# A change to a kernel

A Trainium2 kernel in Tile. Each change is traced through the code before it is run; then its result is given, and at the end why.

## The inputs

From the reference program:

~~~python
D_MODEL = 2048
BATCH = 1
SEQ = 128
DEPTH = 2
DEC_BATCH = 1
DEC_SEQ = 128
PAST_LEN = 128
GRID_W = 64
H_RET = 8
DK_RET = 128
DV_RET = 128
D_RET = H_RET * DV_RET
H_ATT = 8
H_KV = 2
G_ATT = H_ATT // H_KV
DH_ATT = 128
D_ATT = H_ATT * DH_ATT
D_MIX = D_RET + D_ATT
D_IN = 2 * H_RET * DK_RET + 2 * H_RET * DV_RET + H_ATT * DH_ATT + 2 * H_KV * DH_ATT
WINDOW = 128
BLOCK = 128
D_FF = 5632
CONV_W = 3
N_MOD = 6
ROPE_BASE = 10000.0
EPS = 1e-6
NEG_INF = -1e30
kernel_name = "hybrid_retention_swa_prefix_dit_step"
_drawn_inputs = setup_inputs
def setup_inputs(seed: int = 0) -> dict:
    key = jax.random.key(seed)
    ks = jax.random.split(key, 20)
    f32 = jnp.float32
    nrm = lambda k, shape, s: jax.random.normal(k, shape, f32) * s
    base_decay = jnp.log1p(-(2.0 ** (-5.0 - jnp.arange(H_RET, dtype=f32))))
    return {
        "x_prompt": nrm(ks[0], (BATCH, SEQ, D_MODEL), 1.0),
        "x_sample": nrm(ks[1], (DEC_BATCH, DEC_SEQ, D_MODEL), 1.0),
        "cache_k": nrm(ks[2], (DEC_BATCH, DEPTH, H_KV, PAST_LEN, DH_ATT), 1.0),
        "cache_v": nrm(ks[3], (DEC_BATCH, DEPTH, H_KV, PAST_LEN, DH_ATT), 1.0),
        "state_ret": nrm(ks[4], (DEC_BATCH, DEPTH, 2, H_RET, DK_RET, DV_RET), 0.1),
        "c": nrm(ks[5], (DEC_BATCH, D_MODEL), 1.0),
        "c_ctx": nrm(ks[6], (D_MODEL,), 1.0),
        "w_mod": nrm(ks[7], (DEPTH, D_MODEL, N_MOD * D_MODEL), 0.5 * D_MODEL ** -0.5),
        "b_mod": nrm(ks[8], (DEPTH, N_MOD * D_MODEL), 0.02),
        "w_in": nrm(ks[9], (DEPTH, D_MODEL, D_IN), D_MODEL ** -0.5),
        "w_out": nrm(ks[10], (DEPTH, D_MIX, D_MODEL), D_MIX ** -0.5),
        "ret_log_decay": base_decay * (1.0 + nrm(ks[11], (DEPTH, 2, H_RET), 0.05)),
        "ret_gn": 1.0 + nrm(ks[12], (DEPTH, D_RET), 0.02),
        "att_sink": nrm(ks[13], (DEPTH, H_ATT), 0.5),
        "w_up": nrm(ks[14], (DEPTH, D_MODEL, 2 * D_FF), D_MODEL ** -0.5),
        "conv_w": nrm(ks[15], (DEPTH, CONV_W, 2 * D_FF), CONV_W ** -0.5),
        "conv_b": nrm(ks[16], (DEPTH, 2 * D_FF), 0.02),
        "w_down": nrm(ks[17], (DEPTH, D_FF, D_MODEL), D_FF ** -0.5),
        "final_gain": 1.0 + nrm(ks[18], (D_MODEL,), 0.02),
    }
def setup_inputs(seed=0):
    import zlib
    import numpy as np
    out = dict(_drawn_inputs(seed))
    spreads = {}
    factors = {'cache_k': 2.903,
     'state_ret': 2.98,
     'ret_gn': 8.0,
     'att_sink': 8.0,
     'conv_b': 7.386,
     'final_gain': 2.843}
    for name, (base, spread) in spreads.items():
        noise = np.random.default_rng([zlib.crc32(name.encode()), seed]).standard_normal(out[name].shape)
        drawn = base * np.exp(spread * noise) if base else spread * noise
        out[name] = __import__('jax').numpy.asarray(drawn.astype(out[name].dtype))
    for name, factor in factors.items():
        out[name] = (out[name] * factor).astype(out[name].dtype)
    return out
~~~

## The kernel

This version passes the check below. Parts that the changes do not touch are left out, as marked.

~~~python
from collections import deque
from contextlib import ExitStack
import concourse.bass as bass
import concourse.tile as tile
from concourse import mybir
from concourse._compat import with_exitstack
F32 = mybir.dt.float32
F32R = mybir.dt.float32r
AF = mybir.ActivationFunctionType
ALU = mybir.AluOpType
AX = mybir.AxisListType
P = 128
D = 2048
KC = D // P
DEPTH = 2
NH = 8
FF = 5632
FC = FF // P
EPS = 1e-6
SCALE = 128 ** -0.5
PIECE = 8
UNIT = 32
LOOK = 3
RAWB = 3
THIRDS = ((0, 16), (16, 16), (32, 12))
_C = {}
_n = 0
for _name, _w in (("ident", 128), ("perm", 128), ("cos", 128), ("sin", 128), ("diff", 128), ("sel", 2),
                  ("idx", 4), ("cc", 2 * KC), ("bmod", DEPTH * 96), ("convw", DEPTH * 3 * 2 * FC),
                  ("convb", DEPTH * 2 * FC), ("gn", DEPTH * NH), ("gain", KC), ("sink", DEPTH * NH),
                  ("lgd", DEPTH * 2 * NH)):
# ... lines 32 to 104 stand in the diff
        for (a, x), (b, y) in zip(knots, knots[1:]):
# ... lines 106 to 143 stand in the diff
    events.append(("norm2", None))
    loads, where = [], {}
    def need(key):
        if key not in where:
            where[key] = len(loads)
# ... lines 149 to 165 stand in the diff
    ps_d = ctx.enter_context(tc.tile_pool(name="ps_d", bufs=1, space=bass.MemoryType.PSUM))
# ... lines 167 to 173 stand in the diff
    mhalf = one.tile([P, 2], F32, name="mhalf")
    ssq = one.tile([P, 256], F32, name="ssq")
    rb = one.tile([P, 256], F32, name="rb")
    KT = one.tile([P, 2, 3, P], F32, name="KT")
    vtok = one.tile([P, 3, 2, P], F32, name="vtok")
    Dt = one.tile([P, NH, P], F32, name="Dt")
    dec = one.tile([P, 4, NH], F32, name="dec")
    def C(name, lo=0, n=None):
        o, w = _C[name]
        n = w - lo if n is None else n
        return cst[:, o + lo:o + lo + n]
    ident = C("ident")
    def aux():
        return ps_x.tile([P, 512], F32, tag="x", name="aux")
    modT = {}
    raw, consumed, nload = {}, [0] * len(loads), [0]
    def pump():
        while nload[0] < len(loads):
            i = nload[0]
            if len(raw) >= RAWB:
                return
            key = loads[i]
            t = wp.tile([P, UNIT * P], F32, tag="raw", name="raw")
            if key[0] == "main":
                u = units[key[1]]
                n = u["n"] * P
# ... lines 200 to 207 stand in the diff
        consumed[where[key]] = 1
# ... lines 209 to 246 stand in the diff
        while side:
            try:
                next(side[0])
# ... lines 250 to 259 stand in the diff
        while nsplit[0] < min(n, len(pieces)):
            j = nsplit[0]
            p = pieces[j]
            key = ("main", p["u"])
            r = raw[key][:, p["a"] * P:(p["a"] + PIECE) * P]
            hi = sp_.tile([P, PIECE * P], F32R, tag="hi", name="hi")
            lo = sp_.tile([P, PIECE * P], F32R, tag="lo", name="lo")
            nc.scalar.copy(hi, r)
            nc.vector.tensor_tensor(lo, r, hi.bitcast(F32), op=ALU.subtract)
            hi_t[j], lo_t[j] = hi, lo
            if p["lastp"]:
                done(key)
            nsplit[0] += 1
    def square(kc, first):
# ... lines 274 to 280 left out
    def norm1():
        ps = aux()
        for s in range(2):
            nc.tensor.matmul(ps[:, s:s + 1], ssq[:, P * s:P * s + P], mean, start=True, stop=True)
        ms = tp.tile([P, 2], F32, tag="ms", name="ms")
        nc.vector.tensor_scalar_add(ms, ps[:, 0:2], EPS)
        rs = tp.tile([P, 2], F32, tag="rs", name="rs")
        nc.gpsimd.tensor_tensor(rs, ms, mhalf, op=ALU.pow)
        dg = tp.tile([P, 256], F32, tag="t1", name="dg", bufs=4)
        for s in range(2):
            nc.vector.tensor_scalar_mul(dg[:, P * s:P * s + P], ident, rs[:, s:s + 1])
        diag[0] = dg
    def norm2():
# ... lines 294 to 311 stand in the diff
                nc.vector.scalar_tensor_tensor(hT[:, kc, 256 + P * s:384 + P * s], u[:, a], sh,
                                               hT[:, kc, a].bitcast(F32), op0=ALU.add, op1=ALU.subtract)
# ... lines 314 to 344 stand in the diff
        nc.vector.tensor_tensor(out if out is not None else t, ps[:, 0:256], t, op=ALU.add)
        return t
# ... lines 347 to 365 stand in the diff
            v = 2 if kind == "out" else 5
            for s in range(2):
                a = slice(P * s, P * s + P)
                nc.vector.scalar_tensor_tensor(xT[:, nt, a], t[:, a], modT[l][:, v, nt, s:s + 1], xT[:, nt, a],
# ... lines 370 to 375 stand in the diff
        for k in range(2):
            f = c + k * FC
            src = r[:, 2 * i + k, :].rearrange("p (s t) -> p s t", s=2)
            t = cv[:, k, :, :]
            w = [C("convw", (l * 3 + j) * 2 * FC + f, 1) for j in range(3)]
            nc.scalar.activation(t, src, AF.Identity, bias=C("convb", l * 2 * FC + f, 1), scale=w[1])
            nc.vector.scalar_tensor_tensor(t[:, :, 1:P], src[:, :, 0:P - 1], w[0], t[:, :, 1:P],
                                           op0=ALU.mult, op1=ALU.add)
            nc.vector.scalar_tensor_tensor(t[:, :, 0:P - 1], src[:, :, 1:P], w[2], t[:, :, 0:P - 1],
                                           op0=ALU.mult, op1=ALU.add)
            o.append(t.rearrange("p s t -> p (s t)"))
        nc.scalar.activation(o[0], o[0], AF.Silu)
# ... lines 388 to 398 stand in the diff
            nc.vector.tensor_scalar_mul(dec[:, 2 + d, :], lg, C("idx", 2 + d, 1))
        nc.scalar.activation(dec, dec, AF.Exp)
        nc.vector.tensor_scalar_mul(dec[:, 2:4, :], dec[:, 2:4, :], SCALE)
        yield
        for h in range(NH):
            t = tp.tile([P, 256], F32, tag="t1", name="dtmp", bufs=4)[:, 0:P]
            nc.vector.tensor_scalar(Dt[:, h, :], C("diff"), 0.0, C("lgd", 2 * l * NH + h, 1), op0=ALU.max,
                                    op1=ALU.mult)
# ... lines 407 to 414 stand in the diff
    def rope(dst, src, n):
        ps = aux()
        v = ps[:, 0:n * P].rearrange("p (n t) -> p n t", n=n)
        nc.tensor.matmul(v, C("perm"), src, start=True, stop=True)
        t = tp.tile([P, 4, P], F32, tag="t2", name="rt", bufs=3)[:, 0:n, :]
        nc.vector.tensor_tensor(t, v, C("sin").unsqueeze(1).to_broadcast([P, n, P]), op=ALU.mult)
# ... lines 421 to 426 stand in the diff
        rope(KT[:, :, 1, :], r[:, 0:2, P:256], 2)
        nc.scalar.copy(KT[:, :, 0, :], r[:, 0:2, 0:P])
        ps = aux()
        for s in range(2):
            for k in range(2):
# ... lines 432 to 443 stand in the diff
            for i, h in enumerate(heads):
                rhs = KT[:, g, 0, :] if s == 0 else KT[:, g, 1:3, :]
# ... lines 446 to 452 stand in the diff
            nc.vector.scalar_tensor_tensor(mx, mx, SCALE, sink, op0=ALU.mult, op1=ALU.max)
            nc.vector.tensor_tensor(es, sink, mx, op=ALU.subtract)
            nc.vector.tensor_scalar_mul(nm, mx, -1.0)
            pr = tp.tile([P, 512], F32, tag="t2", name="pr", bufs=3)
            pv = pr.rearrange("p (h k) -> p h k", h=nh)
            nc.scalar.activation(es, es, AF.Exp)
            for i in range(nh):
                nc.scalar.activation(pv[:, i, :], sv[:, i, :], AF.Exp, bias=nm[:, i:i + 1], scale=SCALE,
                                     accum_out=sm[:, i:i + 1])
# ... lines 462 to 492 stand in the diff
        for s in range(2):
            a = slice(P * s, P * s + P)
            nc.tensor.matmul(ps[:, a], k[:, a], q[:, a], start=True, stop=True)
            nc.tensor.transpose(ps[:, 256 + P * s:384 + P * s], v[:, a], ident)
        ra = tp.tile([P, 4, P], F32, tag="t2", name="ra", bufs=3)
        st, vt = ra[:, 0:2, :], ra[:, 2:4, :]
        nc.vector.scalar_tensor_tensor(st, ps[:, 0:256].rearrange("p (s t) -> p s t", s=2), SCALE,
                                       Dt[:, h, :].unsqueeze(1).to_broadcast([P, 2, P]), op0=ALU.mult, op1=ALU.mult)
        nc.scalar.copy(vt, ps[:, 256:512].rearrange("p (s t) -> p s t", s=2))
        ps2 = aux()
        nc.tensor.transpose(ps2[:, 0:P], k[:, 0:P], ident)
        rk = tp.tile([P, 4, P], F32, tag="t2", name="rk", bufs=3)
        kt, vd = rk[:, 0, :], rk[:, 1:3, :]
        nc.scalar.copy(kt, ps2[:, 0:P])
# ... lines 507 to 510 left out
        ps = aux()
# ... lines 512 to 515 left out
        o, kv = ro[:, 0:2, :], ro[:, 2:4, :]
# ... lines 517 to 522 left out
        nc.scalar.copy(kv, ps2[:, 0:256].rearrange("p (s t) -> p s t", s=2))
        nc.scalar.dma_start(io["new_state"][l, h], kv)
        bs = tp.tile([P, 2, 6], F32, tag="bs", name="bs")
        ag = tp.tile([P, 2, 2], F32, tag="ag", name="ag")
        rs = tp.tile([P, 2], F32, tag="grs", name="grs")
# ... lines 528 to 531 left out
        nc.vector.tensor_scalar_add(rs, ag[:, :, 1], EPS)
        nc.gpsimd.tensor_tensor(rs, rs, mhalf, op=ALU.pow)
        yield
# ... lines 535 to 540 stand in the diff
        yf = tp.tile([P, 256], F32, tag="t1", name="ry", bufs=4)
# ... lines 542 to 555 stand in the diff
        nc.gpsimd.memset(mhalf, -0.5)
# ... lines 557 to 581 stand in the diff
            nc.vector.scalar_tensor_tensor(t, t, C("gain", kc, 1), rb, op0=ALU.mult, op1=ALU.mult)
            if kc % 4 == 3:
                eng = nc.sync if kc % 8 == 3 else nc.scalar
                eng.dma_start(io["yT"][:, kc - 3:kc + 1, :], xT[:, kc - 3:kc + 1, :])
def layout(inputs):
    import numpy as np
# ... lines 588 to 612 stand in the diff
    arrays["cache_kT"] = np.ascontiguousarray(a["cache_k"][0].transpose(0, 3, 1, 2))
    arrays["cache_v"] = np.ascontiguousarray(a["cache_v"][0].transpose(0, 2, 1, 3))
    arrays["state"] = np.ascontiguousarray(a["state_ret"][0].transpose(0, 2, 3, 1, 4))
    cst = np.zeros((P, NCST), f)
    def put(name, v):
        o, w = _C[name]
        cst[:, o:o + w] = np.asarray(v, f).reshape(P, w)
    i = np.arange(P)
    put("ident", np.eye(P))
    j = i % 64
    perm = np.zeros((P, P))
# ... lines 624 to 652 left out
def kernel(**inputs):
# ... lines 654 to 657 left out
    arrays = {f"in_{k}": v for k, v in layout(inputs).items()}
    io = {}
    for k, v in arrays.items():
        io[k[3:]] = nc.dram_tensor(k, v.shape, mybir.dt.from_np(v.dtype), kind="ExternalInput").ap()
    for k, s in OUTS.items():
        io[k] = nc.dram_tensor(f"out_{k}", s, F32, kind="ExternalOutput").ap()
# ... lines 664 to 668 left out
    nk = res["new_kT"].transpose(0, 2, 3, 1)[None]
    nv = res["new_vT"].transpose(0, 2, 3, 1)[None]
    ns = res["new_state"].transpose(0, 3, 1, 2, 4)[None]
    out = (y[None, :P], y[None, P:], nk, nv, ns)
    return tuple(np.ascontiguousarray(o) for o in out)
~~~

## The check

Each version is built for the chip and then run in the instruction-level simulator with its race detector on. The run must end, and the outputs must be finite and agree with the reference within bounds. A version can fail by a data race, a semaphore race, a deadlock, NaN or inf, wrong values, a read of memory that it has not written, or a refusal by the build. The simulator fills memory that was never written with NaN and refuses most reads of bytes that still belong to an earlier tile. Tile gives a tile its slot at its first write; tiles of one tag take their slots in the order in which the code first writes them, while other ready work may be reordered; a deadlock over slots is found when the kernel is built.

## Change 1, to the kernel above

~~~diff
--- before.py
+++ after.py
@@ -32,73 +32,89 @@
     _C[_name] = (_n, _w)
     _n += _w
 NCST = _n
-def build_groups():
-    groups = []
-    def add(kind, l, ns, kcs, first, **kw):
-        nk = len(kcs)
-        major = nk - 4 if first else nk - 8
+WIDE = 8
+WNAME = {"kv": "w_in", "q": "w_in", "ret": "w_in", "out": "w_out", "up": "w_up", "down": "w_down"}
+def build_work():
+    groups, items = [], []
+    def add(kind, l, ns, kcs, **kw):
+        groups.append(dict(kind=kind, l=l, ns=ns, kcs=kcs, key=f"{WNAME[kind]}{l}", parts=1, **kw))
+        return len(groups) - 1
+    def item(gi, kcs, part=0, major=0):
         order = [(i, kc) for kc in kcs[:major] for i in range(4)]
         order += [(i, kc) for i in range(4) for kc in kcs[major:]]
-        groups.append(dict(kind=kind, l=l, ns=ns, kcs=kcs, order=order, **kw))
+        items.append(dict(g=gi, order=order, part=part))
+    def duo(ga, gb):
+        order = [(i, kc) for kc in full[:12] for i in range(8)]
+        order += [(i + k, kc) for i in range(0, 8, 2) for k in range(2) for kc in full[12:]]
+        items.append(dict(g=ga, gb=gb, order=order, part=0))
     full = list(range(KC))
+    mix = list(range(8, 16)) + list(range(8))
     for l in range(DEPTH):
-        add("kv", l, [40, 41, 42, 43], full, True)
-        add("q", l, [32, 33, 34, 35], full, False, g=0)
-        add("q", l, [36, 37, 38, 39], full, False, g=1)
-        for h in range(NH):
-            add("ret", l, [h, 8 + h, 16 + h, 24 + h], full, False, h=h)
-        mix = list(range(8, 16)) + list(range(8))
+        heads = [add("kv", l, [40, 41, 42, 43], full)]
+        heads += [add("q", l, [32 + 4 * g + i for i in range(4)], full, g=g) for g in range(2)]
+        heads += [add("ret", l, [h, 8 + h, 16 + h, 24 + h], full, h=h) for h in range(NH)]
+        if l == 0:
+            for q in range(3):
+                for gi in heads[:WIDE]:
+                    groups[gi]["parts"] = 4
+                    item(gi, full[4 * q:4 * q + 4], q)
+            for i in (0, 1, 2, 8, 3, 4, 9, 5, 6, 7, 10):
+                item(heads[i], full[12:] if i < WIDE else full, 3 if i < WIDE else 0)
+        else:
+            duo(heads[0], heads[1])
+            for gi in heads[2:]:
+                item(gi, full)
         for j in range(4):
-            add("out", l, [4 * j + i for i in range(4)], mix, j == 0)
+            item(add("out", l, [4 * j + i for i in range(4)], mix), mix, major=12 if j == 0 else 0)
         for t, (c0, nc_) in enumerate(THIRDS):
             for c in range(c0, c0 + nc_, 2):
-                add("up", l, [c, FC + c, c + 1, FC + c + 1], full, t == 0 and c == c0, c=c, c0=c0)
+                gi = add("up", l, [c, FC + c, c + 1, FC + c + 1], full, c=c, c0=c0)
+                if c == 2:
+                    duo(gi - 1, gi)
+                elif c > 2:
+                    item(gi, full)
+            kcs = list(range(nc_))
             for j in range(4):
-                add("down", l, [4 * j + i for i in range(4)], list(range(nc_)), j == 0, c0=c0,
-                    last=(t == len(THIRDS) - 1))
-    return groups
-WNAME = {"kv": "w_in", "q": "w_in", "ret": "w_in", "out": "w_out", "up": "w_up", "down": "w_down"}
-def build_units(groups):
-    units, length = [], {}
-    for gi, g in enumerate(groups):
-        key = f"{WNAME[g['kind']]}{g['l']}"
-        for a in range(0, len(g["order"]), UNIT):
-            n = min(UNIT, len(g["order"]) - a)
-            units.append(dict(g=gi, a=a, n=n, key=key, off=length.get(key, 0)))
-            length[key] = length.get(key, 0) + n
-    return units, length
+                gi = add("down", l, [4 * j + i for i in range(4)], kcs, c0=c0, last=t == len(THIRDS) - 1)
+                item(gi, kcs, major=nc_ - 4 if j == 0 else 0)
+    pieces, units, length = [], [], {}
+    for it in items:
+        g = groups[it["g"]]
+        key = g["key"]
+        for a in range(0, len(it["order"]), PIECE):
+            if not units or units[-1]["key"] != key or units[-1]["n"] == UNIT:
+                if units:
+                    pieces[-1]["lastp"] = True
+                units.append(dict(key=key, n=0, off=length.get(key, 0), tiles=[]))
+            u = units[-1]
+            tiles = it["order"][a:a + PIECE]
+            pieces.append(dict(u=len(units) - 1, a=u["n"], it=it, first=a == 0, tiles=tiles, lastp=False))
+            base = g.get("c0", 0) if g["kind"] == "down" else 0
+            ns = g["ns"] + (groups[it["gb"]]["ns"] if "gb" in it else [])
+            u["tiles"] += [(base + kc, ns[n]) for n, kc in tiles]
+            u["n"] += PIECE
+            length[key] = length.get(key, 0) + PIECE
+    pieces[-1]["lastp"] = True
+    return groups, items, pieces, units, length
+MU = KC * KC // UNIT
 MODSEQ = [(0, 2), (0, 3), (0, 4), (0, 5), (1, 0), (1, 1), (1, 2), (1, 3), (1, 4), (1, 5)]
 @with_exitstack
 def body(ctx: ExitStack, tc: tile.TileContext, io):
     nc = tc.nc
-    groups = build_groups()
-    units, _ = build_units(groups)
-    pieces = []
-    for ui, u in enumerate(units):
-        for a in range(0, u["n"], PIECE):
-            pieces.append(dict(u=ui, a=a, g=u["g"], o=u["a"] + a, lastp=a + PIECE >= u["n"]))
+    groups, items, pieces, units, _ = build_work()
+    events = []
+    mods = [(l, v, u) for l, v in MODSEQ for u in range(MU)]
+    issued = [0]
     gstart = {}
     for j, p in enumerate(pieces):
-        gstart.setdefault(p["g"], j)
-    events = []
-    mods = [(l, v, b, h) for l, v in MODSEQ for b in range(4) for h in range(2)]
-    issued = [0]
-    glast = {}
-    for gi, g in enumerate(groups):
-        glast[(g["kind"], g["l"])] = gi
-    def first_group(kind, l):
-        return min(gi for gi, g in enumerate(groups) if g["kind"] == kind and g["l"] == l)
+        g = groups[p["it"]["g"]]
+        gstart.setdefault((g["kind"], g["l"]), j)
     def mod_event():
         if issued[0] < len(mods):
             events.append(("mod", mods[issued[0]]))
             issued[0] += 1
-    knots = [(8, 0)]
-    knots.append((gstart[first_group("up", 0)] - 1, 24))
-    knots.append((gstart[first_group("down", 0)] - 8, 32))
-    knots.append((gstart[first_group("kv", 1)] - 8, 51))
-    knots.append((gstart[first_group("out", 1)] - 8, 60))
-    knots.append((gstart[first_group("up", 1)] - 8, 72))
-    knots.append((gstart[first_group("down", 1)] - 8, 80))
+    knots = [(16 * 3, 0), (gstart["up", 0] - 1, 3 * MU), (gstart["down", 0] - 8, 4 * MU),
+             (gstart["kv", 1] - 8, 7 * MU), (gstart["up", 1] - 8, 9 * MU), (gstart["down", 1] - 8, 10 * MU)]
     def quota(j):
         if j <= knots[0][0]:
             return 0
@@ -106,38 +122,52 @@
             if j <= b:
                 return x + (y - x) * (j - a) // (b - a)
         return knots[-1][1]
-    for gi, g in enumerate(groups):
-        j0 = gstart[gi]
-        npc = len(g["order"]) // PIECE
-        if gi == 0:
-            for b in range(4):
-                for v in (1, 0):
-                    for h in range(2):
-                        events.append(("mod", (0, v, b, h)))
-                    if b == 0 and v == 1:
-                        events.append(("presplit", LOOK))
-                events.append(("side", None))
-                events.append(("h", (0, 0, range(4 * b, 4 * b + 4))))
-                events.append(("piece", j0 + 2 * b))
-                events.append(("piece", j0 + 2 * b + 1))
-            continue
-        start = g["kind"] in ("kv", "up") and gi == first_group(g["kind"], g["l"])
-        if start:
-            w = 0 if g["kind"] == "kv" else 1
-            mod_event()
+    def startup(b, i):
+        for h in range(MU // 8):
+            events.append(("mod0", (0, 1 - i // 2, b, MU // 8 * (i % 2) + h)))
+    for i in range(4):
+        startup(0, i)
+        if i == 2:
             events.append(("norm1", None))
-            mod_event()
+            events.append(("presplit", LOOK))
+    events.append(("norm2", None))
+    events.append(("fin", None))
+    events.append(("h", (0, 0, range(0, 4))))
+    events.append(("tables", 0))
+    nq = 2 * WIDE
+    for j, p in enumerate(pieces):
+        g = groups[p["it"]["g"]]
+        kind, l = g["kind"], g["l"]
+        if "gb" in p["it"] and p["first"]:
+            w = 0 if kind == "kv" else 1
+            start = j
+            for _ in range(MU // 8):
+                mod_event()
+            events.append(("norm1", None))
+            for _ in range(MU // 8):
+                mod_event()
             events.append(("norm2", None))
-            mod_event()
-            events.append(("h", (g["l"], w, range(0, 4))))
-        for j in range(j0, j0 + npc):
-            events.append(("piece", j))
-            k = 4 + 2 * (j - j0)
-            if start and k < KC:
-                events.append(("h", (g["l"], w, range(k, k + 2))))
-            if not start:
-                while issued[0] < quota(j):
-                    mod_event()
+            for k in range(2):
+                events.append(("h", (l, w, range(k, k + 1))))
+            chunks = deque(range(2, KC))
+        hs = []
+        if "gb" in p["it"]:
+            for _ in range(2 if (j - start) % 3 == 2 else 1):
+                if chunks:
+                    hs.append(chunks.popleft())
+            hs = (l, w, hs)
+        events.append(("piece", (j, hs)))
+        if j < 3 * nq:
+            q, i = divmod(j, nq)
+            if i in (0, 4, 7, 10):
+                startup(q + 1, (0, 4, 7, 10).index(i))
+            if i == 11:
+                events.append(("fin", None))
+            if i >= 11 and i < 15:
+                events.append(("h", (0, 0, range(4 * q + i - 7, 4 * q + i - 6))))
+        elif not hs:
+            while issued[0] < quota(j):
+                mod_event()
     while issued[0] < len(mods):
         mod_event()
     events.append(("norm1", None))
@@ -149,17 +179,17 @@
             loads.append(key)
     sp = 0
     for ev, arg in events:
-        if ev == "mod":
-            need(("mod", arg))
+        if ev in ("mod", "mod0"):
+            need((ev, arg))
         elif ev in ("presplit", "piece"):
-            upto = min(arg + LOOK + 1 if ev == "piece" else arg, len(pieces))
+            upto = min(arg[0] + LOOK + 1 if ev == "piece" else arg, len(pieces))
             while sp < upto:
                 need(("main", pieces[sp]["u"]))
                 sp += 1
     one = ctx.enter_context(tc.tile_pool(name="one", bufs=1))
     wp = ctx.enter_context(tc.tile_pool(name="wp", bufs=RAWB))
     sp_ = ctx.enter_context(tc.tile_pool(name="split", bufs=LOOK + 1))
-    gp = ctx.enter_context(tc.tile_pool(name="grp", bufs=3))
+    gp = ctx.enter_context(tc.tile_pool(name="grp", bufs=11))
     tp = ctx.enter_context(tc.tile_pool(name="tmp", bufs=1))
     ps_m = ctx.enter_context(tc.tile_pool(name="ps_m", bufs=5, space=bass.MemoryType.PSUM))
     ps_x = ctx.enter_context(tc.tile_pool(name="ps_x", bufs=2, space=bass.MemoryType.PSUM))
@@ -167,7 +197,6 @@
     cst = one.tile([P, NCST], F32, name="cst")
     xT = one.tile([P, KC, 256], F32, name="xT")
     hT = one.tile([P, KC, 512], F32R, name="hT")
-    yT = one.tile([P, KC, 512], F32R, name="yT")
     sc = one.tile([P, 2 * KC + 30], F32, name="sc")
     ones = one.tile([P, P], F32, name="ones")
     mean = one.tile([P, 1], F32, name="mean")
@@ -200,8 +229,10 @@
                 src = io[u["key"]][u["off"] * P * P:(u["off"] + u["n"]) * P * P]
                 nc.sync.dma_start(t[:, :n], src.rearrange("(p f) -> p f", p=P))
             else:
-                l, v, b, h = key[1]
-                nc.sync.dma_start(t, io["w_mod"][l, v, b, h])
+                src = io["w_" + key[0]]
+                for i in key[1]:
+                    src = src[i]
+                nc.sync.dma_start(t, src)
             raw[key] = t
             nload[0] += 1
     def done(key):
@@ -209,38 +240,67 @@
         del raw[key]
         pump()
     md = [None]
-    def emit_mod(l, v, b, h):
-        key = ("mod", (l, v, b, h))
+    def new_mod(l):
+        if l not in modT:
+            modT[l] = one.tile([P, 6, KC, 2], F32, tag="modT", name="modT", bufs=2)
+        md[0] = ps_d.tile([P, 512], F32, name="md")
+    def close_mod(fin):
+        mod_fin()
+        ev = tp.tile([P, 512], F32, tag="mev", name="mev")
+        nc.scalar.copy(ev, md[0])
+        pend.append((fin, ev))
+    def emit_mod0(v, b, h):
+        key = ("mod0", (0, v, b, h))
         t = raw[key]
-        if l not in modT:
-            modT[l] = gp.tile([P, 6, KC, 2], F32, tag="modT", name="modT", bufs=2)
         if h == 0:
-            md[0] = ps_d.tile([P, 512], F32, name="md")
-        for i in range(8):
-            kc = 8 * h + i
+            new_mod(0)
+        nk = 4 * KC // MU
+        for i in range(nk):
+            kc = nk * h + i
             j = kc % 4
             nc.tensor.matmul(md[0][32 * j:32 * j + 32, :], sc[:, 2 * kc:2 * kc + 32], t[:, 512 * i:512 * i + 512],
                              start=kc < 4, stop=kc >= 12)
         done(key)
-        if h == 1:
-            mod_fin()
-            ev = tp.tile([P, 512], F32, tag="mev", name="mev")
-            nc.scalar.copy(ev, md[0])
-            pend.append((l, v, b, ev))
+        def fin(ps):
+            dst = modT[0][:, v, 4 * b:4 * b + 4, :]
+            nc.vector.tensor_reduce(dst, ps.rearrange("p (c j s) -> p c s j", c=4, j=4)[:, :, 0:2, :], axis=AX.X,
+                                    op=ALU.add)
+            bias = C("bmod", v * KC + 4 * b, 4)
+            nc.vector.tensor_tensor(dst, dst, bias.unsqueeze(2).to_broadcast([P, 4, 2]), op=ALU.add)
+            if v == 1:
+                nc.vector.tensor_scalar_add(dst, dst, 1.0)
+        if h == MU // 4 - 1:
+            close_mod(fin)
+    def emit_mod(l, v, u):
+        key = ("mod", (l, v, u))
+        t = raw[key]
+        if u == 0:
+            new_mod(l)
+        nk = KC // MU
+        for i in range(nk):
+            kc = nk * u + i
+            for j in range(4):
+                nc.tensor.matmul(md[0][32 * j:32 * j + 32, :], sc[:, 2 * kc:2 * kc + 32],
+                                 t[:, 2048 * i + 512 * j:2048 * i + 512 * j + 512], start=kc == 0, stop=kc == KC - 1)
+        done(key)
+        def fin(ps):
+            dst = modT[l][:, v, :, :].rearrange("p (j c) s -> p c j s", j=4)
+            bias = C("bmod", l * 96 + v * KC, KC).rearrange("p (j c) -> p c j", j=4)
+            nc.vector.tensor_tensor(dst, ps.rearrange("p (c j s) -> p c j s", c=4, j=4)[:, :, :, 0:2],
+                                    bias.unsqueeze(3).to_broadcast([P, 4, 4, 2]), op=ALU.add)
+            if v in (1, 4):
+                nc.vector.tensor_scalar_add(modT[l][:, v, :, :], modT[l][:, v, :, :], 1.0)
+        if u == MU - 1:
+            close_mod(fin)
     pend = []
     def mod_fin():
         if not pend:
             return
-        l, v, b, ev = pend.pop()
+        fin, ev = pend.pop()
         ps = aux()
         for i in range(4):
-            nc.tensor.matmul(ps[:, 2 * i:2 * i + 2], ev[:, P * i:P * i + P], C("sel"), start=True, stop=True)
-        dst = modT[l][:, v, 4 * b:4 * b + 4, :]
-        bias = C("bmod", l * 96 + v * KC + 4 * b, 4)
-        nc.vector.tensor_tensor(dst, ps[:, 0:8].rearrange("p (c s) -> p c s", s=2),
-                                bias.unsqueeze(2).to_broadcast([P, 4, 2]), op=ALU.add)
-        if v in (1, 4):
-            nc.vector.tensor_scalar_add(dst, dst, 1.0)
+            nc.tensor.transpose(ps[:, P * i:P * i + P], ev[:, P * i:P * i + P], ident)
+        fin(ps)
     side = deque()
     def step_side():
         mod_fin()
@@ -250,10 +310,6 @@
                 return
             except StopIteration:
                 side.popleft()
-    def flush_side():
-        mod_fin()
-        while side:
-            step_side()
     hi_t, lo_t = {}, {}
     nsplit = [0]
     def split_upto(n):
@@ -294,18 +350,24 @@
         ps = aux()
         nc.tensor.matmul(ps[:, 0:256], ones, diag[0], start=True, stop=True)
         nc.scalar.copy(rb, ps[:, 0:256])
-    def emit_h(l, w, kcs):
+    def emit_h(l, w, kcs, between=None):
         m = modT[l]
+        us = []
         for kc in kcs:
             u = tp.tile([P, 256], F32, tag="t1", name="hu", bufs=4)
+            us.append(u)
             for s in range(2):
                 a = slice(P * s, P * s + P)
                 nc.vector.scalar_tensor_tensor(u[:, a], xT[:, kc, a], m[:, 3 * w + 1, kc, s:s + 1], rb[:, a],
                                                op0=ALU.mult, op1=ALU.mult)
+        if between:
+            between()
+        for kc, u in zip(kcs, us):
             for s in range(2):
                 a = slice(P * s, P * s + P)
                 sh = m[:, 3 * w, kc, s:s + 1]
                 nc.scalar.activation(hT[:, kc, a], u[:, a], AF.Identity, bias=sh)
+        for kc, u in zip(kcs, us):
             for s in range(2):
                 a = slice(P * s, P * s + P)
                 sh = m[:, 3 * w, kc, s:s + 1]
@@ -314,31 +376,110 @@
     cur = {}
     def emit_piece(j):
         p = pieces[j]
-        gi = p["g"]
+        it = p["it"]
+        gi = it["g"]
         g = groups[gi]
-        src = yT if g["kind"] in ("out", "down") else hT
-        if p["o"] == 0:
+        if g["parts"] > 1:
+            wide_piece(j, p, gi, g)
+            return
+        if "gb" in it:
+            duo_piece(j, p, it)
+            return
+        if p["first"]:
             cur.clear()
             cur["ps"] = [ps_m.tile([P, 512], F32, tag="m", name="acc") for _ in range(4)]
             cur["n"] = [0] * 4
-        nk = len(g["kcs"])
+        nk = len(it["order"]) // 4
         fin = []
-        for i in range(PIECE):
-            n, kc = g["order"][p["o"] + i]
+        for i, (n, kc) in enumerate(p["tiles"]):
             ps = cur["ps"][n]
             first = cur["n"][n] == 0
             cur["n"][n] += 1
             last = cur["n"][n] == nk
-            nc.tensor.matmul(ps, hi_t[j][:, P * i:P * i + P], src[:, kc, :], start=first, stop=False,
-                             skip_group_check=True)
-            nc.tensor.matmul(ps[:, 0:256], lo_t[j][:, P * i:P * i + P], src[:, kc, 0:256], start=False, stop=last,
+            src = Y(kc) if g["kind"] in ("out", "down") else hT[:, kc, :]
+            nc.tensor.matmul(ps, hi_t[j][:, P * i:P * i + P], src, start=first, stop=False, skip_group_check=True)
+            nc.tensor.matmul(ps[:, 0:256], lo_t[j][:, P * i:P * i + P], src[:, 0:256], start=False, stop=last,
                              skip_group_check=True)
             if last:
                 fin.append(n)
+            if i == PIECE // 2 - 1 and len(side) > 1:
+                step_side()
         del hi_t[j], lo_t[j]
+        todo = list(later)
+        later.clear()
         for n in fin:
             evac(gi, g, n, cur["ps"][n])
+        for t in todo:
+            ffn_pair(*t)
+    def wide_piece(j, p, gi, g):
+        n0, part = p["tiles"][0][0], p["it"]["part"]
+        ps = ps_m.tile([P, 512], F32, tag="m", name="acc")
+        for i, (n, kc) in enumerate(p["tiles"]):
+            out = ps[:, 256 * (n - n0):256 * (n - n0) + 256]
+            k = kc % 4
+            triple(out, j, i, hT[:, kc, :], k == 0, k == 3)
+            if i == PIECE // 2 - 1 and len(side) > 1:
+                step_side()
+        del hi_t[j], lo_t[j]
+        if part == 0:
+            if n0 == 0:
+                grp[gi] = gp.tile([P, 4, 256], F32, tag="g4", name="grp")
+            nc.scalar.copy(grp[gi][:, n0:n0 + 2, :], ps.rearrange("p (n t) -> p n t", n=2))
+        else:
+            r = grp[gi][:, n0:n0 + 2, :]
+            nc.vector.tensor_tensor(r, ps.rearrange("p (n t) -> p n t", n=2), r, op=ALU.add)
+        if part == g["parts"] - 1 and n0 == 2:
+            start_task(gi, g)
+    def triple(out, j, i, src, first, last):
+        hi, lo = (t[j][:, P * i:P * i + P] for t in (hi_t, lo_t))
+        nc.tensor.matmul(out, hi, src[:, 0:256], start=first, stop=False, skip_group_check=True)
+        nc.tensor.matmul(out, hi, src[:, 256:512], start=False, stop=False, skip_group_check=True)
+        nc.tensor.matmul(out, lo, src[:, 0:256], start=False, stop=last, skip_group_check=True)
+    def duo_piece(j, p, it):
+        if p["first"]:
+            cur.clear()
+            cur["ps"] = [ps_m.tile([P, 512], F32, tag="m", name="acc") for _ in range(4)]
+        for i, (n, kc) in enumerate(p["tiles"]):
+            out = cur["ps"][n // 2][:, 256 * (n % 2):256 * (n % 2) + 256]
+            triple(out, j, i, hT[:, kc, :], kc == 0 and n % 2 == 0, kc == KC - 1)
+        del hi_t[j], lo_t[j]
+        todo = list(later)
+        later.clear()
+        n, kc = p["tiles"][-1]
+        if kc == KC - 1:
+            gi = it["gb"] if n >= 4 else it["g"]
+            n = n % 4 - 1
+            if n == 0:
+                grp[gi] = gp.tile([P, 4, 256], F32, tag="g4", name="grp")
+            ps = cur["ps"][p["tiles"][-1][0] // 2]
+            nc.scalar.copy(grp[gi][:, n:n + 2, :], ps.rearrange("p (n t) -> p n t", n=2))
+            after(gi, groups[gi], n + 1)
+        for t in todo:
+            ffn_pair(*t)
+    def after(gi, g, n):
+        if g["kind"] == "up":
+            if n % 2 == 1:
+                c = g["c"] + n // 2
+                later.append((g["l"], grp[gi], n // 2, c, c - g["c0"]))
+            if n == 3:
+                del grp[gi]
+        elif n == 3:
+            start_task(gi, g)
+    def start_task(gi, g):
+        kind, l, r = g["kind"], g["l"], grp.pop(gi)
+        if kind == "kv":
+            side.append(kv_task(l, r))
+        elif kind == "q":
+            side.append(q_task(l, g["g"], r))
+        elif kind == "ret":
+            side.append(ret_task(l, g["h"], r))
+    ytile = {}
+    def Y(kc, new=False):
+        if new and kc // 2 not in ytile:
+            ytile[kc // 2] = gp.tile([P, 2, 512], F32R, tag="g4", name="ypair")
+        return ytile[kc // 2][:, kc % 2, :]
     grp = {}
+    later = []
     def add_halves(out, ps):
         t = tp.tile([P, 256], F32, tag="t1", name="tb", bufs=4)
         nc.scalar.copy(t, ps[:, 256:512])
@@ -347,19 +488,11 @@
     def evac(gi, g, n, ps):
         kind, l = g["kind"], g["l"]
         if kind in ("kv", "q", "ret", "up"):
-            if n == 0:
-                grp[0] = gp.tile([P, 4, 256], F32, tag="grp", name="grp")
-            r = grp[0]
+            if gi not in grp:
+                grp[gi] = gp.tile([P, 4, 256], F32, tag="g4", name="grp")
+            r = grp[gi]
             add_halves(r[:, n, :], ps)
-            if kind == "up" and n % 2 == 1:
-                ffn_pair(l, r, n // 2, g["c"] + n // 2, g["c"] + n // 2 - g["c0"])
-            if n == 3:
-                if kind == "kv":
-                    side.append(kv_task(l, r))
-                elif kind == "q":
-                    side.append(q_task(l, g["g"], r))
-                elif kind == "ret":
-                    side.append(ret_task(l, g["h"], r))
+            after(gi, g, n)
         else:
             t = add_halves(None, ps)
             nt = g["ns"][n]
@@ -370,6 +503,10 @@
                                                op0=ALU.mult, op1=ALU.add)
             if kind == "out" or g["last"]:
                 square(nt, nt == 0)
+            if nt == KC - 1:
+                ytile.clear()
+            if nt == 0 and kind == "down" and g["last"] and l + 1 < DEPTH:
+                side.append(layer_tables(l + 1))
     def ffn_pair(l, r, i, c, ca):
         o = []
         cv = tp.tile([P, 2, 2, P], F32, tag="t2", name="cv", bufs=3)
@@ -388,11 +525,10 @@
         nc.vector.tensor_tensor(o[1], o[0], o[1], op=ALU.mult)
         split_act(ca, o[1])
     def split_act(kc, src):
-        nc.scalar.copy(yT[:, kc, 0:256], src)
-        nc.vector.tensor_tensor(yT[:, kc, 256:512], src, yT[:, kc, 0:256].bitcast(F32), op=ALU.subtract)
+        y = Y(kc, True)
+        nc.scalar.copy(y[:, 0:256], src)
+        nc.vector.tensor_tensor(y[:, 256:512], src, y[:, 0:256].bitcast(F32), op=ALU.subtract)
     def layer_tables(l):
-        nc.scalar.dma_start(KT[:, :, 2, :], io["cache_kT"][l])
-        nc.scalar.dma_start(vtok[:, 2, :, :], io["cache_v"][l])
         for d in range(2):
             lg = C("lgd", (2 * l + d) * NH, NH)
             nc.vector.tensor_scalar_mul(dec[:, d, :], lg, C("idx", d, 1))
@@ -407,8 +543,7 @@
             nc.vector.tensor_scalar(t, C("diff"), 0.0, C("lgd", (2 * l + 1) * NH + h, 1), op0=ALU.min,
                                     op1=ALU.mult)
             nc.vector.tensor_tensor(Dt[:, h, :], Dt[:, h, :], t, op=ALU.subtract)
-            if h % 4 == 3:
-                yield
+            yield
         nc.scalar.activation(Dt, Dt, AF.Exp)
         nc.vector.tensor_tensor(Dt, Dt, ident.unsqueeze(1).to_broadcast([P, NH, P]), op=ALU.add)
         yield
@@ -421,6 +556,8 @@
         nc.vector.tensor_tensor(dst, src, C("cos").unsqueeze(1).to_broadcast([P, n, P]), op=ALU.mult)
         nc.vector.tensor_tensor(dst, dst, t, op=ALU.add)
     def kv_task(l, r):
+        nc.scalar.dma_start(KT[:, :, 2, :], io["cache_kT"][l])
+        nc.scalar.dma_start(vtok[:, 2, :, :], io["cache_v"][l])
         yield
         nc.scalar.dma_start(io["new_kT"][l], r[:, 0:2, 0:P])
         nc.scalar.dma_start(io["new_vT"][l], r[:, 2:4, 0:P])
@@ -432,12 +569,14 @@
                 nc.tensor.transpose(ps[:, (2 * s + k) * P:(2 * s + k + 1) * P], r[:, 2 + k, P * s:P * s + P], ident)
         nc.scalar.copy(vtok[:, 0:2, :, :], ps.rearrange("p (s k d) -> p s k d", s=2, k=2))
         yield
-        yield from layer_tables(l)
     def q_task(l, g, r):
         yield
         rope(r[:, :, P:256], r[:, :, P:256], 4)
         yield
-        for s, heads in ((0, range(4)), (1, range(2)), (1, range(2, 4))):
+        batches = ((0, range(4)), (1, range(2)), (1, range(2, 4)))
+        prs = {}
+        def scores(j):
+            s, heads = batches[j]
             nh = len(heads)
             nb = 4 // nh
             ps = aux()
@@ -446,7 +585,7 @@
                 nc.tensor.matmul(ps[:, i * nb * P:(i + 1) * nb * P], r[:, h, P * s:P * s + P], rhs,
                                  start=True, stop=True)
             sv = ps.rearrange("p (h k) -> p h k", h=nh)
-            st = tp.tile([P, 5, 4], F32, tag="st", name="st")
+            st = tp.tile([P, 5, 4], F32, tag="st", name="st", bufs=2)
             mx, es, sm, rc, nm = (st[:, i, 0:nh] for i in range(5))
             sink = C("sink", l * NH + 4 * g + heads[0], nh)
             nc.vector.tensor_reduce(mx, sv, axis=AX.X, op=ALU.max)
@@ -462,31 +601,50 @@
             nc.vector.tensor_tensor(sm, sm, es, op=ALU.add)
             nc.vector.reciprocal(rc, sm)
             nc.vector.tensor_tensor(pv, pv, rc.unsqueeze(2).to_broadcast([P, nh, nb * P]), op=ALU.mult)
-            yield
+            prs[j] = pr
+        def flip(j):
+            pr = prs.pop(j)
             ps = aux()
             for i in range(4):
                 nc.tensor.transpose(ps[:, P * i:P * i + P], pr[:, P * i:P * i + P], ident)
             pt = tp.tile([P, 512], F32, tag="t2", name="pt", bufs=3)
             nc.scalar.copy(pt, ps)
-            yield
+            prs[j, "t"] = pt
+        def mix(j):
+            s, heads = batches[j]
+            nh = len(heads)
+            nb = 4 // nh
             ps = aux()
             o = ps[:, 0:nh * P].rearrange("p (h t) -> p h t", h=nh)
-            ptv = pt.rearrange("p (h b t) -> p h b t", h=nh, b=nb)
+            ptv = prs.pop((j, "t")).rearrange("p (h b t) -> p h b t", h=nh, b=nb)
             for b in range(nb):
                 nc.tensor.matmul(o, vtok[:, s + b, g, :], ptv[:, :, b, :], start=b == 0, stop=b == nb - 1)
-            c = 8 + 4 * g + heads[0]
-            hi = yT[:, c:c + nh, P * s:P * s + P]
-            nc.scalar.copy(hi, o)
-            nc.vector.tensor_tensor(yT[:, c:c + nh, 256 + P * s:384 + P * s], o, hi.bitcast(F32), op=ALU.subtract)
+            for i in range(0, nh, 2):
+                c = 8 + 4 * g + heads[i]
+                Y(c, True)
+                yt = ytile[c // 2]
+                hi = yt[:, :, P * s:P * s + P]
+                nc.scalar.copy(hi, o[:, i:i + 2, :])
+                nc.vector.tensor_tensor(yt[:, :, 256 + P * s:384 + P * s], o[:, i:i + 2, :], hi.bitcast(F32),
+                                        op=ALU.subtract)
+        for f, j in ((scores, 0), (scores, 1), (flip, 0), (mix, 0), (scores, 2), (flip, 1), (mix, 1), (None, 0),
+                     (flip, 2), (mix, 2)):
+            if f:
+                f(j)
             yield
     s0 = {}
-    def load_s0(l, h):
+    horder = []
+    for it in items:
+        g = groups[it["g"]]
+        if g["kind"] == "ret" and it["part"] == g["parts"] - 1:
+            horder.append((g["l"], g["h"]))
+    def load_s0(i):
+        if i >= len(horder):
+            return
+        l, h = horder[i]
         s0[l, h] = gp.tile([P, 2, P], F32, tag="s0", name="s0", bufs=2)
         nc.scalar.dma_start(s0[l, h], io["state"][l, h])
     def ret_task(l, h, r):
-        if h == 0:
-            load_s0(l, 0)
-            load_s0(l, 1)
         yield
         q, k, v = (r[:, i, :] for i in range(3))
         ps = aux()
@@ -535,6 +693,7 @@
         for s in range(2):
             nc.vector.tensor_scalar(o[:, s, :], o[:, s, :], ag[:, s, 0:1], rs[:, s:s + 1], op0=ALU.subtract,
                                     op1=ALU.mult)
+        yield
         ps = aux()
         for s in range(2):
             nc.tensor.transpose(ps[:, P * s:P * s + P], o[:, s, :], ident)
@@ -542,14 +701,13 @@
         nc.vector.scalar_tensor_tensor(yf, ps[:, 0:256], C("gn", l * NH + h, 1), r[:, 3, :], op0=ALU.mult,
                                        op1=ALU.mult)
         split_act(h, yf)
-        if h + 2 < NH:
-            load_s0(l, h + 2)
+        load_s0(horder.index((l, h)) + 2)
         yield
     with tc.manual_schedule():
         nc.scalar.dma_start(cst, io["cst"])
         pump()
-        for i in range(4):
-            nc.scalar.dma_start(xT[:, 4 * i:4 * i + 4, :], io["xT"][:, 4 * i:4 * i + 4, :])
+        for i in range(2):
+            nc.scalar.dma_start(xT[:, 8 * i:8 * i + 8, :], io["xT"][:, 8 * i:8 * i + 8, :])
         nc.gpsimd.memset(sc, 0.0)
         nc.gpsimd.memset(ones, 1.0)
         nc.gpsimd.memset(mean, 1.0 / D)
@@ -557,25 +715,33 @@
         nc.scalar.activation(sc[:, 0:2 * KC], C("cc"), AF.Silu)
         for kc in range(KC):
             square(kc, kc == 0)
-        norm1()
-        norm2()
+        load_s0(0)
+        load_s0(1)
         for ev, arg in events:
             if ev == "mod":
                 emit_mod(*arg)
+            elif ev == "mod0":
+                emit_mod0(*arg[1:])
             elif ev == "presplit":
                 split_upto(arg)
-            elif ev == "side":
-                flush_side()
+            elif ev == "fin":
+                mod_fin()
             elif ev == "norm1":
-                flush_side()
+                mod_fin()
                 norm1()
             elif ev == "norm2":
                 norm2()
+            elif ev == "tables":
+                side.append(layer_tables(arg))
             elif ev == "h":
                 emit_h(*arg)
             else:
-                split_upto(arg + LOOK + 1)
-                emit_piece(arg)
+                j, hs = arg
+                if hs:
+                    emit_h(*hs, between=lambda: split_upto(j + LOOK + 1))
+                else:
+                    split_upto(j + LOOK + 1)
+                emit_piece(j)
                 step_side()
         for kc in range(KC):
             t = xT[:, kc, :]
@@ -588,25 +754,21 @@
     a = {k: np.asarray(v) for k, v in inputs.items()}
     f = np.float32
     arrays = {}
-    groups = build_groups()
-    units, length = build_units(groups)
+    groups, _, _, units, length = build_work()
     for key, n in length.items():
         arrays[key] = np.empty(n * P * P, f)
     tiled = {}
     for u in units:
-        g = groups[u["g"]]
-        name = WNAME[g["kind"]]
-        if u["key"] not in tiled:
-            w = a[name][g["l"]]
-            tiled[u["key"]] = w.reshape(w.shape[0] // P, P, w.shape[1] // P, P)
-        base = g["c0"] if g["kind"] == "down" else 0
-        od = g["order"][u["a"]:u["a"] + u["n"]]
-        ks = [base + kc for _, kc in od]
-        ns = [g["ns"][n] for n, _ in od]
-        t = tiled[u["key"]][ks, :, ns, :]
-        arrays[u["key"]][u["off"] * P * P:(u["off"] + u["n"]) * P * P] = t.transpose(1, 0, 2).reshape(-1)
-    wm = a["w_mod"].reshape(DEPTH, 2, 8, P, 6, 4, 512)
-    arrays["w_mod"] = np.ascontiguousarray(wm.transpose(0, 4, 5, 1, 3, 2, 6)).reshape(DEPTH, 6, 4, 2, P, 4096)
+        key = u["key"]
+        if key not in tiled:
+            w = a[key[:-1]][int(key[-1])]
+            tiled[key] = w.reshape(w.shape[0] // P, P, w.shape[1] // P, P)
+        t = tiled[key][[k for k, _ in u["tiles"]], :, [n for _, n in u["tiles"]], :]
+        arrays[key][u["off"] * P * P:(u["off"] + u["n"]) * P * P] = t.transpose(1, 0, 2).reshape(-1)
+    wm = a["w_mod"][:1, :, :2 * D].reshape(1, MU // 4, 4 * KC // MU, P, 2, 4, 512)
+    arrays["w_mod0"] = np.ascontiguousarray(wm.transpose(0, 4, 5, 1, 3, 2, 6)).reshape(1, 2, 4, MU // 4, P, UNIT * P)
+    wm = a["w_mod"].reshape(DEPTH, MU, KC // MU, P, 6, D)
+    arrays["w_mod"] = np.ascontiguousarray(wm.transpose(0, 4, 1, 3, 2, 5)).reshape(DEPTH, 6, MU, P, UNIT * P)
     xp = a["x_prompt"].reshape(P, KC, P).transpose(2, 1, 0)
     xs = a["x_sample"].reshape(P, KC, P).transpose(2, 1, 0)
     arrays["xT"] = np.ascontiguousarray(np.concatenate([xp, xs], axis=2))
~~~

### Trace

1. Inventory, in diff order.
- `build_work` replaces `build_groups` and `build_units`: new item order, quarter items (`parts` 4), `duo` items, units packed across items.
- Events: `mod0` start-up, `knots`, per-piece `hs` chunks, `fin`, `tables`; no `flush_side`.
- `gp` goes to bufs=11; `yT` goes; tag "g4" holds group tiles and Y pairs; modT moves to `one`.
- Modulation: `emit_mod0`, `emit_mod`, transposes in `mod_fin`.
- `emit_h` reordered with `between`; `wide_piece`, `triple`, `duo_piece`, `later`, `Y`.
- Tables and cache loads moved; `q_task` pipelined with `st` bufs=2; s0 follows `horder`; extra yield in `ret_task`; `layout` rewritten.

2. Work order in layer 0. A quarter item has 4x4=16 tiles, so 2 pieces; 3 quarters x 8 groups give pieces 0-47. Then kv 48-49, q0 50-51, q1 52-53, h5 54-61, h0 62-63, h1 64-65, h6 66-73, h2 74-75, h3 76-77, h4 78-79, h7 80-87, out from 88, up from 120.

3. hT before its reads. `range(0, 4)` precedes piece 0. For q=0, i=11..14 gives kc 4..7, ahead of piece 16; q=2 gives 12..15 ahead of 48. Each needs modT block b=q+1: `startup` runs after i=0,4,7,10, `close_mod` fires at h==1 and the `mod_fin` in `step_side` at the end of piece i=11 drains it. Duo: kc 0,1 first, then chunk 2 before its piece 0, two chunks every third piece. Piece k (k<12) reads kc=k, and the 14 chunks are out by piece 10, before kc 12..15 at piece 12. Once they run out `hs` is `(l, w, [])`, still truthy, so `between` still splits. Holds.

4. PSUM bits in duo. `kc == 0 and n % 2 == 0` sets start for n=0, clearing the whole bank. n=1 starts with False at columns 256:512. The Trainium skill's PSUM page says a matmul without first_mm overwrites where the bit is clear, and the clear covers the full 2 KiB bank. n=0 then continues at kc=1 with its bits set. No later start touches the bank. In `wide_piece` n0+1 starts with True, but n0 has finished all four kc by then, and only bits are cleared, not data. Correct.

5. Duo evacuation. The tail order makes each piece (i, 12..15),(i+1, 12..15); the last tile has n=1,3,5,7 and kc=15. `n % 4 - 1` gives 0,2,0,2, and `gb` serves n>=4. In pieces 0..11 the last kc is at most 11, so nothing is evacuated early.

6. Do 11 "g4" slots deadlock? Eight group tiles are live after pieces 0-15. kv's last read comes at its second step, end of piece 50: 7. q0 is appended at 51 and steps s1(51), s2(52), s3(53), s4-s5(54); in 55 the mid step s6 (`mix` 0) writes pairs 4,5: 9; evac of h5 n=0: 10; s7 (`scores` 2) is q0's last read: 9. q0 ends at 58, q1 s1. q1 s2..s4 at 59..61, s5-s6 at 62: pairs 6,7 arrive with q1, h0-h4, h5 and pairs 4,5 live: 1+5+1+4=11. Exactly full, no wait on a later reader. s7 at 63 ends q1: 10. h6 n=0 at 67: 11.

7. Now 11 live and h5 must write pair 2. In `ret_task` the last read of r is the stt with `r[:, 3, :]` into yf, which precedes `split_act(h, yf)`. The wait is therefore on an earlier vector instruction: 11 stays 11. h0 exchanges for pair 0; h1 finds pair 0: 10. h6, h2 exchange. h7's tile at 81 sees h3, h4 and eight pairs, at most 10, so 11. It fits provided h1 is finished, which comes around piece 74. Up then starts with all old pairs dead after out. A third needs at most 8 pairs plus one or two groups.

8. Is Y written before out reads it? Out n-major reads kc 4..7 from piece 94; kc 0..3 from 92. Counting about five steps per ret task (lines 507-510 are left out and may hold a yield), h7 begins at the end of 87 and finishes around 91; a sixth step still fits by 93. In layer 1 each h has eight pieces for its steps, and q1 ends around piece 34 of the layer with no backlog left. Good.

9. Deferred `ffn_pair`. The last up channel is written after the first down piece's matmuls, which read kc 0,1. With `major=nc_ - 4` kc 15 (or 11) comes several pieces later. `ytile.clear()` at nt==15 follows all matmuls on those pairs.

10. Modulation maths. `emit_mod0`: nk=8, h 0..1; transposed block c holds quadrant j at 32j; the reduce over j yields [P,4,2]. `emit_mod`: quadrant j holds columns 512j.., block c gives chunk 4j+c, matching "(j c)". Rows sc 2kc..2kc+32 reach at most column 62, the full memset width. Four start flags, at kc==0, hit different quadrants, whose zero regions are separate. Operands carry three free dimensions. All of `ev` is written, since four 32-row outputs fill 128 partitions.

11. Modulation timing. quota at 94 is 24*46/71=15, so (0,2) is done before out evacuates. 24 at 119 covers v 3,4, and `mod_fin` before `norm1` drains the last. down0-8 has 32 (v5), kv1-8 has 56 (needs 48 for layer 1's v 0,1; 56 covers (1,2)), up1-8 has 72, down1-8 has 80. `mev` has one slot: `close_mod` calls `mod_fin` first.

12. Temporaries. `emit_h` over four kc holds four t1 tiles of 4; dg is last read in norm2 before it. q_task t2: pr0, pr1, pt0 make 3; pr2, pr1, pt1 make 3. Split tiles: 4 pieces live of 4, as `LOOK + 1`. PSUM 5+2+1 banks.

13. Space is near the limit, so in bytes, padded to 32: `one` tiles 69024 with modT 1536, wp 49152, split 32768, g4 45056, s0 2048, t1 4096, t2 6144, mev 2048, small ones about 384: 212256 against about 212,800. yT's 32768 equals 8x4096 added; net growth is one st, 96. Left-out lines show no further tag, so this fits.

14. State and tables. `horder` starts (0,5),(0,0),(0,1), the order of last-part items and so of tasks; loads 0,1 come early, then index+2. `layer_tables(1)` is queued in layer 0's last down, after all layer 0 ret tasks, and takes 10 steps out of about 19 pieces. Table 0 ends well before 66. KT and vtok cache loads come in kv_task before q.

15. Layout. `tiled[ks, :, ns, :]` gives (n,P,P), transposed to p,n,col, as loaded. w_mod0 is (1,2,4,2,P,4096), w_mod (2,6,8,P,4096); keys index them. Loads are ordered by the same event walk, `arg[0] + LOOK + 1` matching `split_upto(j + LOOK + 1)`.

16. Weighing: no fault found. The riskiest access is the first write of a Y pair with all 11 g4 slots taken, closed by the stt on `r[:, 3, :]` standing before `split_act(h, yf)`. Remaining doubt lies in the unseen yields of `ret_task` and the margin of about 550 bytes. The forecast is a pass.

Verdict before the run: it passes the check (chance of passing: 87 in 100).

### Result

The version passed the check.

## Why change 1 passed

A near version deadlocked:

~~~text
DeadlockException: Deadlock detected!
Tile ypair_2649 (needed by I-2650, InstTensorCopy from kernel.py::572) is waiting for a slot of tag 'g4' of pool 'grp' (bufs=9); all of that tag's slots are held by grp_2371, grp_544, grp_624, grp_693, grp_780, grp_857, ypair_2357, ypair_2360, ypair_2646.
Tile aux_2697 (needed by I-2698, InstMatmult from kernel.py::554) is waiting for a slot of tag 'x' of pool 'ps_x' (bufs=2); all of that tag's slots are held by aux_2644, aux_2669.
[cut]
~~~

From that version to this one (the hunks that bear on the fault; 22 others are left out):

~~~diff
--- before.py
+++ after.py
@@ -21,6 +21,6 @@
 PIECE = 8
 UNIT = 32
-LOOK = 2
-RAWB = 4
+LOOK = 3
+RAWB = 3
 THIRDS = ((0, 16), (16, 16), (32, 12))
 _C = {}
@@ -172,5 +190,5 @@
     wp = ctx.enter_context(tc.tile_pool(name="wp", bufs=RAWB))
     sp_ = ctx.enter_context(tc.tile_pool(name="split", bufs=LOOK + 1))
-    gp = ctx.enter_context(tc.tile_pool(name="grp", bufs=9))
+    gp = ctx.enter_context(tc.tile_pool(name="grp", bufs=11))
     tp = ctx.enter_context(tc.tile_pool(name="tmp", bufs=1))
     ps_m = ctx.enter_context(tc.tile_pool(name="ps_m", bufs=5, space=bass.MemoryType.PSUM))
~~~

The tightest place is tag `g4`, which group tiles and Y pairs share under `bufs=11`. When q1's `mix(0)` runs in piece 62, h0 to h4, h5 and pairs 4 and 5 are live, and it writes two more pairs: 10 slots, or 11 while q1's own tile still awaits `scores(2)`.

The near version differs there by `bufs=9`. Its message lists nine holders: six `grp` tiles and three `ypair` tiles, with `ypair_2649` wanting a tenth. The likely reading is h0 to h4 plus h5 (`grp_2371`), and pairs 4, 5 and 6. q1's tile is likely gone because TensorE ran ahead into `scores(2)`. The held groups belong to ret tasks queued behind q1, so none frees a slot. The second wait, on `aux_2697`, likely follows: `aux_2644` waits to be copied into the missing pair.

Two more slots cover this. Later, `split_act(h, yf)` follows the read of `r[:, 3, :]`, so a ret task frees its group before it needs a pair. The rule comes from the stated Tile slot behaviour and the message.

The 8192 bytes for two slots are paid by `RAWB = 3` (16384 less), while `LOOK = 3` adds 8192; the recounted total is 212256 of about 212,800.

On a chip. No chip run of this version is shown, and a pass in the simulator leaves that open.

The trace in hindsight. Step 6 decided it: its count of 11 at piece 62 lands on the point where the near version, with 9 slots, stopped. Steps 7 and 8 rest partly on left-out lines: "Counting about five steps per ret task" and "provided h1 is finished" assume the yields of `ret_task`. The pass settles that the later slot use and the margin of about 550 bytes hold in this build. Step 13's sum recounts to 212256, with modT's 1536 added to the 69024.

To carry over. When long-lived tiles of two kinds share one tag, count the live ones at each first write, along the queue order of the tasks, and check that the reader which frees a slot is not queued behind the writer that needs it.
